# A change to a kernel

A Trainium2 kernel in Tile. Each change is traced through the code before it is run; then its result is given, and at the end why.

## The inputs

From the reference program:

~~~python
D_MODEL = 1024
BATCH = 1
SEQ = 128
DEPTH = 2
DEC_BATCH = 1
DEC_SEQ = 512
PAST_LEN = 128
GRID_W = 64
N_MIXERS = 2
N_CONV_LAYERS = (DEPTH + 1) // 2
N_SSD_LAYERS = DEPTH // 2
CONV_WIDTH = 2 * D_MODEL
CONV_K = 31
SSD_INNER = 2 * D_MODEL
SSD_HEAD_DIM = 64
SSD_HEADS = SSD_INNER // SSD_HEAD_DIM
SSD_GROUPS = 4
D_STATE = 128
SSD_CONV_K = 5
CHUNK = 128
XBC_DIM = SSD_INNER + 2 * SSD_GROUPS * D_STATE
SSD_PROJ_DIM = SSD_INNER + XBC_DIM + 2 * SSD_HEADS
EPS = 1e-6
kernel_name = 'conv_ssd_hybrid_diffusion_step'
_drawn_inputs = setup_inputs
def setup_inputs(seed: int = 0) -> dict:
    key = jax.random.key(seed)
    ks = jax.random.split(key, 32)
    f32 = jnp.float32
    nc, ns = N_CONV_LAYERS, N_SSD_LAYERS
    def nrm(k, shape, s):
        return jax.random.normal(k, shape, f32) * s
    def dt_bias(k):
        dt = jnp.exp(jax.random.uniform(k, (ns, SSD_HEADS), f32, math.log(1e-3), math.log(1e-1)))
        return dt + jnp.log(-jnp.expm1(-dt))
    state_shape = (DEC_BATCH, ns, SSD_HEADS, SSD_HEAD_DIM, D_STATE)
    return {
        'x_prompt': nrm(ks[0], (BATCH, SEQ, D_MODEL), 1.0),
        'x_sample': nrm(ks[1], (DEC_BATCH, DEC_SEQ, D_MODEL), 1.0),
        'state_fwd': nrm(ks[2], state_shape, 0.5),
        'state_bwd': nrm(ks[3], state_shape, 0.5),
        'c': nrm(ks[4], (DEC_BATCH, D_MODEL), 1.0),
        'c_ctx': nrm(ks[5], (D_MODEL,), 1.0),
        'ada_w': nrm(ks[6], (DEPTH, D_MODEL, 3 * D_MODEL), 0.5 * D_MODEL ** -0.5),
        'ada_b': nrm(ks[7], (DEPTH, 3 * D_MODEL), 0.02),
        'norm_g': 1.0 + nrm(ks[8], (DEPTH, D_MODEL), 0.1),
        'conv_w_in': nrm(ks[9], (nc, D_MODEL, 3 * CONV_WIDTH), D_MODEL ** -0.5),
        'conv_b_in': nrm(ks[10], (nc, 3 * CONV_WIDTH), 0.02),
        'conv_w_dw': nrm(ks[11], (nc, CONV_K, CONV_WIDTH), CONV_K ** -0.5),
        'conv_b_dw': nrm(ks[12], (nc, CONV_WIDTH), 0.02),
        'conv_ln_g': 1.0 + nrm(ks[13], (nc, CONV_WIDTH), 0.1),
        'conv_ln_b': nrm(ks[14], (nc, CONV_WIDTH), 0.02),
        'conv_w_out': nrm(ks[15], (nc, CONV_WIDTH, D_MODEL), CONV_WIDTH ** -0.5),
        'ssd_w_in': nrm(ks[16], (ns, D_MODEL, SSD_PROJ_DIM), D_MODEL ** -0.5),
        'ssd_w_conv': nrm(ks[17], (ns, SSD_CONV_K, XBC_DIM), SSD_CONV_K ** -0.5),
        'ssd_b_conv': nrm(ks[18], (ns, XBC_DIM), 0.02),
        'ssd_dt_bias_f': dt_bias(ks[19]),
        'ssd_dt_bias_b': dt_bias(ks[20]),
        'ssd_a_log_f': jnp.log(jax.random.uniform(ks[21], (ns, SSD_HEADS), f32, 1.0, 16.0)),
        'ssd_a_log_b': jnp.log(jax.random.uniform(ks[22], (ns, SSD_HEADS), f32, 1.0, 16.0)),
        'ssd_d': 1.0 + nrm(ks[23], (ns, SSD_HEADS), 0.1),
        'ssd_norm_g': 1.0 + nrm(ks[24], (ns, SSD_INNER), 0.1),
        'ssd_w_out': nrm(ks[25], (ns, SSD_INNER, D_MODEL), SSD_INNER ** -0.5),
        'final_norm_g': 1.0 + nrm(ks[26], (D_MODEL,), 0.1),
    }
def setup_inputs(seed=0):
    import zlib
    import numpy as np
    out = dict(_drawn_inputs(seed))
    spreads = {}
    factors = {'conv_b_in': 8.0, 'conv_b_dw': 6.715, 'conv_ln_b': 8.0, 'ssd_d': 5.682}
    for name, (base, spread) in spreads.items():
        noise = np.random.default_rng([zlib.crc32(name.encode()), seed]).standard_normal(out[name].shape)
        drawn = base * np.exp(spread * noise) if base else spread * noise
        out[name] = jnp.asarray(drawn.astype(out[name].dtype))
    for name, factor in factors.items():
        out[name] = (out[name] * factor).astype(out[name].dtype)
    return out
~~~

## The kernel

This version passes the check below.

~~~python
from contextlib import ExitStack
import concourse.bass as bass
import concourse.tile as tile
from concourse import mybir
from concourse._compat import with_exitstack
F32 = mybir.dt.float32
F32R = mybir.dt.float32r
I32 = mybir.dt.int32
AF = mybir.ActivationFunctionType
ALU = mybir.AluOpType
P = 128
NT = 640
NP = 128
HN = 320
KD = 8
EPS = 1e-6
CK = 31
NH = 32
NG = 4
PW = 642
_C = {}
_n = 0
for _name, _w in (
    ("ng0", 8), ("ng1", 8), ("fg", 8), ("b_in", 48), ("w_dw", 16 * CK), ("b_dw", 16),
    ("ln_g", 16), ("ln_b", 16), ("ada_b", 48), ("cond", 16), ("w_c", 24 * 5), ("b_c", 24),
    ("sn_g", 16), ("dtb", 1), ("alog", 1), ("sel", 2), ("eye", 128), ("d", 32),
):
    _C[_name] = (_n, _n + _w)
    _n += _w
NCST = _n
@with_exitstack
def trunk(ctx: ExitStack, tc: tile.TileContext, a: dict):
    nc = tc.nc
    PSUM = bass.MemoryType.PSUM
    gp = ctx.enter_context(tc.tile_pool(name="gp", bufs=1))
    dr = ctx.enter_context(tc.tile_pool(name="dr", bufs=1, space=bass.MemoryType.DRAM))
    V, S, G, T = nc.vector, nc.scalar, nc.gpsimd, nc.tensor
    cst = gp.tile([P, NCST], F32, name="cst")
    nc.sync.dma_start(out=cst, in_=a["cst"])
    def c(name, i=0, n=1):
        o = _C[name][0] + i
        return cst[:, o : o + n]
    eye = c("eye", 0, 128)
    ones = gp.tile([P, P], F32, name="ones")
    V.memset(ones, 1.0)
    epsb = gp.tile([P, 1], F32, name="epsb")
    V.memset(epsb, EPS)
    x = []
    for k in range(KD):
        t = gp.tile([P, NT], F32, name=f"x{k}")
        nc.sync.dma_start(out=t, in_=a["x"][:, k, :])
        x.append(t)
    def split_w(src, n, sub, pool=gp, bufs=(2, 3, 3)):
        wf = pool.tile([P, 1024], F32, tag="wf", bufs=bufs[0], name="wf")
        nc.sync.dma_start(out=wf[:, :n], in_=src)
        wh = pool.tile([P, 1024], F32R, tag="wh", bufs=bufs[1], name="wh")
        S.copy(out=wh[:, :n], in_=wf[:, :n])
        wl = pool.tile([P, 1024], F32R, tag="wl", bufs=bufs[2], name="wl")
        sub.tensor_sub(out=wl[:, :n], in0=wf[:, :n], in1=wh[:, :n].bitcast(F32))
        return wh, wl
    sc32 = gp.tile([P, KD, 2], F32, name="sc32")
    S.activation(out=sc32, in_=c("cond", 0, 16).rearrange("p (k c) -> p k c", c=2), func=AF.Silu)
    scr = gp.tile([P, KD, 4], F32R, name="scr")
    S.copy(out=scr[:, :, 0:2], in_=sc32)
    V.tensor_sub(out=scr[:, :, 2:4], in0=sc32, in1=scr[:, :, 0:2].bitcast(F32))
    mod = [gp.tile([P, 24, 2], F32, name=f"mod{l}") for l in range(2)]
    def ada_block(l, q, ptile, sub, **kw):
        ps = ptile("ada_ps")
        for kh in range(2):
            wh, wl = split_w(a["w_ada"][l, q, kh], 1024, sub, **kw)
            for k4 in range(4):
                k = kh * 4 + k4
                T.matmul(ps[0:4, 0:256], lhsT=scr[:, k, :], rhs=wh[:, k4 * 256 : k4 * 256 + 256], start=k == 0, stop=False)
                T.matmul(ps[0:4, 0:256], lhsT=scr[:, k, :], rhs=wl[:, k4 * 256 : k4 * 256 + 256], start=False, stop=k == 7)
        row = gp.tile([4, 256], F32, tag="ada_row", bufs=1, name="ada_row")
        V.tensor_copy(out=row, in_=ps[0:4, 0:256])
        ps2 = ptile("ada_ps2")
        for j in range(2):
            T.matmul(ps2[:, 2 * j : 2 * j + 2], lhsT=row[:, j * 128 : j * 128 + 128], rhs=c("sel", 0, 2)[0:4, :], start=True, stop=True)
        for j in range(2):
            V.tensor_scalar(out=mod[l][:, 2 * q + j, :], in0=ps2[:, 2 * j : 2 * j + 2], scalar1=c("ada_b", 24 * l + 2 * q + j), scalar2=None, op0=ALU.add)
    gsc = [gp.tile([P, KD, 2], F32, name=f"gsc{l}") for l in range(2)]
    def ada_scale(l, k):
        V.tensor_scalar(out=gsc[l][:, k, :], in0=mod[l][:, 8 + k, :], scalar1=1.0, scalar2=c(f"ng{l}", k), op0=ALU.add, op1=ALU.mult)
    def dense(ps, wh, wl, wcol, hi, lo, k, first, last):
        ws, wls = wh[:, wcol : wcol + 128], wl[:, wcol : wcol + 128]
        for n, (w, h) in enumerate(((ws, hi), (ws, lo), (wls, hi))):
            for b in range(2):
                T.matmul(ps[:, b, 0:HN], lhsT=w, rhs=h[:, b * HN : b * HN + HN], start=first and n == 0, stop=last and n == 2)
    EVEN = ((0, HN, 0), (HN, NT, 0))
    ODD = ((0, 384, 0), (384, NT, 128))
    def dense_all(ps, wh, wl, tiles, wofs, banks=EVEN):
        nk = len(tiles)
        for b, (t0, t1, at) in enumerate(banks):
            for k, (hi, lo) in enumerate(tiles):
                ws, wls = wh[:, wofs[k] : wofs[k] + 128], wl[:, wofs[k] : wofs[k] + 128]
                for n, (w, t) in enumerate(((ws, hi), (ws, lo), (wls, hi))):
                    T.matmul(ps[:, b, at : at + t1 - t0], lhsT=w, rhs=t[:, t0:t1], start=k == 0 and n == 0, stop=k == nk - 1 and n == 2)
    SEGS = ((0, slice(0, 64)), (1, slice(64, HN)))
    def halves(t):
        return t.rearrange("p (b n) -> p b n", b=2)
    def gated_residual(l, m, ps):
        for cd, sl in SEGS:
            xv = halves(x[m])[:, :, sl]
            V.scalar_tensor_tensor(out=xv, in0=ps[:, :, sl], scalar=mod[l][:, 16 + m, cd : cd + 1], in1=xv, op0=ALU.mult, op1=ALU.add)
    def rms_rstd(tiles, ptile, ttile):
        acc = ttile("rms_acc")
        S.activation(out=acc, in_=tiles[0], func=AF.Square)
        for k in range(1, KD):
            sq = ttile("rms_sq")
            S.activation(out=sq, in_=tiles[k], func=AF.Square)
            V.tensor_add(out=acc, in0=acc, in1=sq)
        rs = ttile("rms_rs")
        for b in range(2):
            ps = ptile("rms_ps")
            T.matmul(ps[:, 0:HN], lhsT=ones, rhs=acc[:, b * HN : b * HN + HN], start=True, stop=True)
            S.activation(out=rs[:, b * HN : b * HN + HN], in_=ps[:, 0:HN], func=AF.Sqrt, scale=1.0 / 1024, bias=epsb)
            V.reciprocal(out=rs[:, b * HN : b * HN + HN], in_=rs[:, b * HN : b * HN + HN])
        return rs
    def hbuf(name, dt=F32R):
        return gp.tile([P, NT], dt, tag="hT", bufs=16, name=name)
    def modulate(l, k, rs, ttile):
        t = ttile("modt")
        V.tensor_mul(out=t, in0=x[k], in1=rs)
        o = ttile("modo") if l else t
        for cd, sl in SEGS:
            tv = halves(t)[:, :, sl]
            ov = tv if l == 0 else halves(o[:, 0:NP] if cd == 0 else o[:, NP:NT])
            V.tensor_scalar(out=ov, in0=tv, scalar1=gsc[l][:, k, cd : cd + 1], scalar2=mod[l][:, k, cd : cd + 1], op0=ALU.mult, op1=ALU.add)
        hi, lo = hbuf("h_hi"), hbuf("h_lo")
        S.copy(out=hi, in_=o)
        V.tensor_sub(out=lo, in0=o, in1=hi.bitcast(F32))
        return hi, lo
    first = {}
    h = []
    pa_ctx = ExitStack()
    pp = pa_ctx.enter_context(tc.tile_pool(name="l0ps", bufs=1, space=PSUM))
    def pada(name):
        return pp.tile([P, 512], F32, tag="ada", bufs=1, name=name)
    def mm(name):
        return pp.tile([P, 2, 512], F32, tag="mm", bufs=2, name=name)
    with tc.tile_pool(name="sp", bufs=1) as sp:
        def stt(name):
            return sp.tile([P, NT], F32, tag="st", bufs=6, name=name)
        rs0 = rms_rstd(x, pada, stt)
        first = [(g, mm(f"u{g}_")) for g in (16, 0)]
        wfirst = []
        for q in range(4):
            kw = dict(pool=sp, bufs=(4, 3, 3))
            ada_block(0, 4 + q, pada, V, **kw)
            ada_block(0, q, pada, V, **kw)
            if q == 0:
                wfirst = [split_w(a["w_in1"][g], 1024, G) for g, _ in first]
            for k in (2 * q, 2 * q + 1):
                ada_scale(0, k)
                h.append(modulate(0, k, rs0, stt))
                for (g, ps), (wh, wl) in zip(first, wfirst):
                    dense(ps, wh, wl, k * 128, *h[k], k, k == 0, k == 7)
    with tc.tile_pool(name="l0", bufs=1) as lp:
        def cs(name, dt=F32):
            return lp.tile([P, NT], dt, tag="cs", bufs=32, name=name)
        s1 = lp.tile([P, NT], F32, name="s1")
        s2 = lp.tile([P, NT], F32, name="s2")
        def in_tile(mt):
            ps = mm(f"u{mt}_")
            wh, wl = split_w(a["w_in1"][mt], 1024, G)
            dense_all(ps, wh, wl, h, [k * 128 for k in range(KD)])
            return ps
        cv = [None] * 16
        eb = []
        for i in range(4):
            t = lp.tile([P, 2, 30], F32, name=f"eb{i}")
            G.memset(t, 0.0)
            eb.append(t)
        def gate(i, psg, psa):
            sg = lp.tile([P, NT], F32, tag="tm", bufs=2, name="sg")
            S.activation(out=halves(sg), in_=psg[:, :, 0:HN], func=AF.Sigmoid, bias=c("b_in", 16 + i))
            v = lp.tile([P, NT], F32, tag="v", bufs=4, name="v")
            V.scalar_tensor_tensor(out=halves(v), in0=psa[:, :, 0:HN], scalar=c("b_in", i), in1=halves(sg), op0=ALU.add, op1=ALU.mult)
            return i, v
        def w_dw(i, tap):
            return c("w_dw", i * CK + tap)
        def rows(t):
            return t.rearrange("p (r w) -> p r w", w=64)
        def conv(items, npool):
            order = sorted((t for t in range(CK) if t != 15), key=lambda t: -abs(t - 15))
            late, taps = order[:npool], order[npool:]
            accp = pp.tile([P, 1536], F32, tag="cva", bufs=1, name="cva")
            accs = [accp[:, n * NT : n * NT + NT] for n in range(len(items))]
            for (i, v), acc in zip(items, accs):
                S.activation(out=acc, in_=v, func=AF.Identity, scale=w_dw(i, 15), bias=c("b_dw", i))
            for tap in taps:
                d = tap - 15
                lo, hi = max(0, -d), min(64, 64 - d)
                for (i, v), acc in zip(items, accs):
                    V.scalar_tensor_tensor(out=rows(acc)[:, :, lo:hi], in0=rows(v)[:, :, lo + d : hi + d], scalar=w_dw(i, tap), in1=rows(acc)[:, :, lo:hi], op0=ALU.mult, op1=ALU.add)
            for (i, v), acc in zip(items, accs):
                out = cv[i]
                e = eb[i % 4]
                S.copy(out=e[:, 0, 14:29], in_=v[:, HN : HN + 15])
                S.copy(out=e[:, 1, 0:15], in_=v[:, 49:64])
                ea = e[:, :, :]
                win = bass.AP(tensor=ea.tensor, offset=ea.offset, ap=[list(ea.ap[0]), [30, 2], [1, 15], [1, 15]])
                wa = w_dw(i, 16)
                wv = bass.AP(tensor=wa.tensor, offset=wa.offset, ap=[list(wa.ap[0]), [-16, 2], [1, 15], [0, 15]])
                pr = lp.tile([P, 2, 15, 15], F32, tag="pr", bufs=1, name="seam")
                G.tensor_tensor(out=pr, in0=win, in1=wv, op=ALU.mult)
                for a0, a1, n in ((0, 8, 7), (0, 4, 4), (0, 2, 2), (0, 1, 1)):
                    G.tensor_add(out=pr[:, :, a0 : a0 + n, :], in0=pr[:, :, a0 : a0 + n, :], in1=pr[:, :, a1 : a1 + n, :])
                tps = []
                for tap in late:
                    d = tap - 15
                    lo, hi = max(0, -d), min(64, 64 - d)
                    tp = lp.tile([P, 10, 51], F32, tag="tp", bufs=3, name="tp")
                    S.activation(out=tp[:, :, 0 : hi - lo], in_=rows(v)[:, :, lo + d : hi + d], func=AF.Copy, scale=w_dw(i, tap))
                    tps.append((tp, lo, hi))
                S.copy(out=out, in_=acc)
                for tp, lo, hi in tps:
                    G.tensor_add(out=rows(out)[:, :, lo:hi], in0=rows(out)[:, :, lo:hi], in1=tp[:, :, 0 : hi - lo])
                oa = out[:, 49:64]
                seam = bass.AP(tensor=oa.tensor, offset=oa.offset, ap=[list(oa.ap[0]), [HN - 49, 2], [1, 15]])
                G.tensor_add(out=seam, in0=seam, in1=pr[:, :, 0, :])
        def ln_sums(i):
            out = cv[i]
            if i == 0:
                G.tensor_copy(out=s1, in_=out)
                S.activation(out=s2, in_=out, func=AF.Square)
            else:
                G.tensor_add(out=s1, in0=s1, in1=out)
                sq = lp.tile([P, NT], F32, tag="tm", bufs=2, name="sq")
                S.activation(out=sq, in_=out, func=AF.Square)
                G.tensor_add(out=s2, in0=s2, in1=sq)
        sz = [None] * 16
        def gated(i):
            if i == 0:
                psg, psa = first[0][1], first[1][1]
            else:
                psg, psa = in_tile(16 + i), in_tile(i)
            return gate(i, psg, psa)
        items = [gated(0), gated(1)]
        for p in range(8):
            nxt = [gated(2 * p + 2), gated(2 * p + 3)] if p < 7 else []
            for i in (2 * p, 2 * p + 1):
                cv[i] = cs(f"cv{i}")
            conv(items, 4 if p < 7 else 0)
            for i in (2 * p, 2 * p + 1):
                ps = in_tile(32 + i)
                sz[i] = cs(f"sz{i}")
                S.activation(out=halves(sz[i]), in_=ps[:, :, 0:HN], func=AF.Silu, bias=c("b_in", 32 + i))
            for i in (2 * p, 2 * p + 1):
                ln_sums(i)
            if p % 2:
                ada_block(0, 8 + p // 2, pada, G)
            items = nxt
        for q in range(8):
            ada_block(1, q, pada, V)
        for k in range(KD):
            ada_scale(1, k)
        mu = lp.tile([P, NT], F32, tag="tm", bufs=2, name="mu")
        rl = lp.tile([P, NT], F32, tag="tm", bufs=2, name="rl")
        for b in range(2):
            sl = slice(b * HN, b * HN + HN)
            p1 = pada("p1")
            T.matmul(p1[:, 0:HN], lhsT=ones, rhs=s1[:, sl], start=True, stop=True)
            p2 = pada("p2")
            T.matmul(p2[:, 0:HN], lhsT=ones, rhs=s2[:, sl], start=True, stop=True)
            S.mul(out=mu[:, sl], in_=p1[:, 0:HN], mul=1.0 / 2048)
            V.tensor_mul(out=rl[:, sl], in0=mu[:, sl], in1=mu[:, sl])
            V.scalar_tensor_tensor(out=rl[:, sl], in0=p2[:, 0:HN], scalar=1.0 / 2048, in1=rl[:, sl], op0=ALU.mult, op1=ALU.subtract)
            V.tensor_scalar(out=rl[:, sl], in0=rl[:, sl], scalar1=0.0, scalar2=None, op0=ALU.max)
            S.activation(out=rl[:, sl], in_=rl[:, sl], func=AF.Sqrt, bias=epsb)
            V.reciprocal(out=rl[:, sl], in_=rl[:, sl])
        yh, yl = [], []
        for i in range(16):
            t = cv[i]
            V.tensor_sub(out=t, in0=t, in1=mu)
            V.tensor_mul(out=t, in0=t, in1=rl)
            S.activation(out=t, in_=t, func=AF.Silu, scale=c("ln_g", i), bias=c("ln_b", i))
            G.tensor_mul(out=sz[i], in0=sz[i], in1=t)
            hi = hbuf("y_hi")
            S.copy(out=hi, in_=sz[i])
            lo = cs("y_lo", F32R)
            V.tensor_sub(out=lo, in0=sz[i], in1=hi.bitcast(F32))
            yh.append(hi)
            yl.append(lo)
        pa_ctx.close()
        po1 = pa_ctx.enter_context(tc.tile_pool(name="o1ps", bufs=1, space=PSUM))
        def mm(name):
            return po1.tile([P, 2, 512], F32, tag="mm", bufs=4, name=name)
        for pi, (m0, nm) in enumerate(((0, 3), (3, 3), (6, 2))):
            pss = [mm(f"o{m0 + j}_") for j in range(nm)]
            for kp in range(8):
                wh, wl = split_w(a[f"w_out1_{pi}"][kp], 2 * nm * 128, G)
                for k2 in range(2):
                    k = 2 * kp + k2
                    for j in range(nm):
                        dense(pss[j], wh, wl, (k2 * nm + j) * 128, yh[k], yl[k], k, k == 0, k == 15)
            for j in range(nm):
                m = m0 + j
                gated_residual(0, m, pss[j])
    pa_ctx.close()
    with tc.tile_pool(name="l1", bufs=1) as lp, tc.tile_pool(name="l1ps", bufs=1, space=PSUM) as pp:
        def pm(name):
            return pp.tile([P, 512], F32, tag="b", bufs=3, name=name)
        def mm(name):
            return pp.tile([P, 2, 512], F32, tag="mm", bufs=2, name=name)
        def t2k(name):
            return lp.tile([P, 656], F32, tag="t2k", bufs=3, name=name)
        def tnt(name):
            return t2k(name)[:, 0:NT]
        rs1 = rms_rstd(x, pm, tnt)
        h = [modulate(1, k, rs1, tnt) for k in range(KD)]
        if "dbg_x1" in a:
            for k in range(KD):
                nc.sync.dma_start(out=a["dbg_x1"][:, k, :], in_=x[k])
        def in_tile(name, src):
            ps = mm(name)
            wh, wl = split_w(src, 1024, V)
            dense_all(ps, wh, wl, h, [k * 128 for k in range(KD)], ODD)
            return ps
        for q in range(8, 12):
            ada_block(1, q, pm, V)
        msk = lp.tile([P, P], I32, name="msk")
        nc.sync.dma_start(out=msk, in_=a["msk"])
        R = slice(0, 64)
        cols1 = [lp.tile([P, P], F32, name=f"cols1_{ch}") for ch in range(5)]
        cols2 = [lp.tile([P, P], F32, name=f"cols2_{ch}") for ch in range(5)]
        decb = lp.tile([P, 64, 5], F32, name="decb")
        acd = dr.tile([64, NT], F32, name="acd")
        decd = dr.tile([64, 5], F32, name="decd")
        if True:
            pdt = in_tile("dt", a["w_dt"])
            def tr(name):
                if name in ("xr", "rp", "e", "q"):
                    return lp.tile([P, NT], F32, tag="yhl", bufs=4, name=name)
                return lp.tile([P, NT], F32, tag="gf", bufs=5, name=name)
            xr, rp, e, q, t, u = (tr(n) for n in ("xr", "rp", "e", "q", "t", "u"))
            xr, rp, e, q, t, u = (z[R, :] for z in (xr, rp, e, q, t, u))
            S.activation(out=xr[:, 0:NP], in_=pdt[R, 0, 0:NP], func=AF.Identity, bias=c("dtb")[R, :])
            S.activation(out=halves(xr[:, NP:NT]), in_=pdt[R, :, 128:384], func=AF.Identity, bias=c("dtb")[R, :])
            V.tensor_scalar(out=rp, in0=xr, scalar1=0.0, scalar2=None, op0=ALU.max)
            V.scalar_tensor_tensor(out=e, in0=xr, scalar=-1.0, in1=xr, op0=ALU.mult, op1=ALU.min)
            S.activation(out=e, in_=e, func=AF.Exp)
            V.tensor_scalar(out=q, in0=e, scalar1=2.0, scalar2=None, op0=ALU.add)
            V.reciprocal(out=q, in_=q)
            V.tensor_mul(out=t, in0=e, in1=q)
            V.tensor_mul(out=t, in0=t, in1=t)
            V.tensor_scalar(out=u, in0=t, scalar1=1.0 / 17, scalar2=None, op0=ALU.mult)
            for n in (15, 13, 11, 9, 7, 5, 3):
                V.scalar_tensor_tensor(out=u, in0=u, scalar=1.0 / n, in1=t, op0=ALU.add, op1=ALU.mult)
            V.tensor_scalar(out=u, in0=u, scalar1=1.0, scalar2=2.0, op0=ALU.add, op1=ALU.mult)
            V.tensor_mul(out=q, in0=q, in1=u)
            V.tensor_mul(out=e, in0=e, in1=q)
            V.tensor_add(out=e, in0=e, in1=rp)
            S.activation(out=u, in_=rp, func=AF.Exp, scale=-1.0)
            V.tensor_mul(out=u, in0=u, in1=q)
            V.tensor_add(out=u, in0=u, in1=rp)
            S.activation(out=u, in_=u, func=AF.Ln)
            V.scalar_tensor_tensor(out=u, in0=xr, scalar=0.0, in1=u, op0=ALU.min, op1=ALU.add)
            an = lp.tile([P, 1], F32, name="an")
            S.activation(out=an[R, :], in_=c("alog")[R, :], func=AF.Exp)
            V.tensor_scalar(out=q, in0=e, scalar1=an[R, :], scalar2=-1.0, op0=ALU.mult, op1=ALU.mult)
            V.memset(t, 1.0)
            t5 = t.rearrange("p (c l) -> p c l", l=128)
            V.memset(t5[0:32, :, 0:1], 0.0)
            V.memset(t5[32:64, :, 127:128], 0.0)
            ac = rp
            V.tensor_tensor_scan(out=ac[0:32, :], data0=t[0:32, :], data1=q[0:32, :], initial=0.0, op0=ALU.mult, op1=ALU.add)
            V.tensor_tensor_scan(out=ac[32:64, ::-1], data0=t[32:64, ::-1], data1=q[32:64, ::-1], initial=0.0, op0=ALU.mult, op1=ALU.add)
            nc.sync.dma_start(out=acd, in_=ac)
            stk1 = tr("stk1")
            stk2 = tr("stk2")
            V.tensor_sub(out=stk1[0:64, :], in0=ac, in1=u)
            ea = xr
            S.activation(out=ea, in_=ac, func=AF.Exp)
            V.tensor_copy(out=stk1[64:128, :], in_=ea)
            a5 = ac.rearrange("p (c l) -> p c l", l=128)
            w5 = t.rearrange("p (c l) -> p c l", l=128)
            V.tensor_sub(out=w5[0:32], in0=a5[0:32, :, 127:128].broadcast_to([32, 5, 128]), in1=a5[0:32])
            V.tensor_sub(out=w5[32:64], in0=a5[32:64, :, 0:1].broadcast_to([32, 5, 128]), in1=a5[32:64])
            S.activation(out=t, in_=t, func=AF.Exp)
            V.tensor_mul(out=stk2[0:64, :], in0=t, in1=e)
            V.tensor_copy(out=stk2[64:128, :], in_=e)
            e5 = ea.rearrange("p (c l) -> p c l", l=128)
            de = lp.tile([P, 5], F32, name="de")
            V.tensor_copy(out=de[0:32, :], in_=e5[0:32, :, 127])
            V.tensor_copy(out=de[32:64, :], in_=e5[32:64, :, 0])
            nc.sync.dma_start(out=decd, in_=de[0:64, :])
            nc.sync.dma_start(out=decb, in_=decd.unsqueeze(0).broadcast_to([P, 64, 5]))
            for ch in range(5):
                for stk, cols in ((stk1, cols1), (stk2, cols2)):
                    pt = pp.tile([P, 512], F32, tag="tr", bufs=1, name="pt")
                    T.transpose(pt[:, 0:128], stk[:, ch * 128 : ch * 128 + 128], eye)
                    S.copy(out=cols[ch], in_=pt[:, 0:128])
        up = []
        for i in range(2):
            t = lp.tile([P, 646], F32, name=f"up{i}")
            G.memset(t[:, 0:2], 0.0)
            G.memset(t[:, 130:132], 0.0)
            G.memset(t[:, 644:646], 0.0)
            up.append(t)
        nup = [0]
        def xbc(name, j, tag, bufs):
            ps = in_tile(name, a["w_xbc"][j])
            u = up[nup[0] % 2]
            nup[0] += 1
            S.copy(out=u[:, 2:130], in_=ps[:, 0, 0:NP])
            S.copy(out=halves(u[:, 132:644]), in_=ps[:, :, 128:384])
            acc = t2k("cacc")[:, 0:PW]
            S.activation(out=acc, in_=u[:, 0:PW], func=AF.Identity, scale=c("w_c", j * 5), bias=c("b_c", j))
            for d in range(1, 5):
                V.scalar_tensor_tensor(out=acc, in0=u[:, d : d + PW], scalar=c("w_c", j * 5 + d), in1=acc, op0=ALU.mult, op1=ALU.add)
            o = lp.tile([P, PW], F32, tag=tag, bufs=bufs, name=name)
            S.activation(out=o, in_=acc, func=AF.Silu)
            return o
        def cofs(ch):
            return 0 if ch == 0 else 2 + ch * 128
        D8 = lambda ap: ap.rearrange("p (h q) -> p h q", h=8)
        def bc64(cols, o):
            return cols[:, o : o + 8].unsqueeze(2).broadcast_to([P, 8, 64])
        grp = {}
        def phase_a(g):
            xt = [lp.tile([P, 512], F32, tag="xt", bufs=10, name=f"xt{g}_{ch}") for ch in range(5)]
            for j in range(4):
                xs = xbc("xs", 4 * g + j, "xs", 1)
                pt = pp.tile([P, 512], F32, tag="tr", bufs=1, name="ptx")
                for ch in range(4):
                    T.transpose(pt[:, ch * 128 : ch * 128 + 128], xs[:, cofs(ch) : cofs(ch) + 128], eye)
                for ch in range(4):
                    S.copy(out=xt[ch][:, j * 128 : j * 128 + 128], in_=pt[:, ch * 128 : ch * 128 + 128])
                pt = pp.tile([P, 512], F32, tag="tr", bufs=1, name="ptx4")
                T.transpose(pt[:, 0:128], xs[:, cofs(4) : cofs(4) + 128], eye)
                S.copy(out=xt[4][:, j * 128 : j * 128 + 128], in_=pt[:, 0:128])
                yield
            B = xbc("B", 16 + g, "bc", 2)
            Bt = lp.tile([P, 5, 128], F32, tag="Bt", bufs=1, name="Bt")
            for c0, c1 in ((0, 4), (4, 5)):
                pt = pp.tile([P, 512], F32, tag="tr", bufs=1, name="ptb")
                for ch in range(c0, c1):
                    T.transpose(pt[:, (ch - c0) * 128 : (ch - c0) * 128 + 128], B[:, cofs(ch) : cofs(ch) + 128], eye)
                S.copy(out=Bt[:, c0:c1, :], in_=pt[:, 0 : (c1 - c0) * 128].rearrange("p (c n) -> p c n", n=128))
            yield
            C = xbc("C", 20 + g, "bc", 2)
            grp[g] = (xt, B, Bt, C, None)
            yield
        def chunk_cols(t, ch):
            if ch == 0:
                return halves(t)[:, :, 0:64]
            o = HN * ((ch - 1) // 2) + 64 + 128 * ((ch - 1) % 2)
            return t[:, o : o + 128]
        last_tr = {}
        def phase_z(g):
            hold = ExitStack()
            xt, B, Bt, C, _ = grp[g]
            zs = [lp.tile([P, 512], F32, tag="zs", bufs=5, name=f"zs{g}_{ch}") for ch in range(5)]
            for hf in range(2):
                ws = [split_w(a["w_z"][2 * g + hf, kh], 1024, V) for kh in range(2)]
                for ch in range(5):
                    ps = pm("pz")
                    if g and ch == 0 and hf == 0:
                        hold.enter_context(tc.issue_after(last_tr[g - 1].ins))
                    for k in range(KD):
                        wh, wl = ws[k // 4]
                        o = (k % 4) * 256
                        for n, (st, mv) in enumerate(((h[k][0], wh), (h[k][0], wl), (h[k][1], wh))):
                            T.matmul(ps[:, 0:256], lhsT=st[:, ch * 128 : ch * 128 + 128], rhs=mv[:, o : o + 256], start=k == 0 and n == 0, stop=k == 7 and n == 2)
                    hold.close()
                    S.activation(out=zs[ch][:, hf * 256 : hf * 256 + 256], in_=ps[:, 0:256], func=AF.Silu)
                    if ch % 2:
                        yield
                yield
            grp[g] = (xt, B, Bt, C, zs)
        def phase_b(g):
            xt, B, Bt, C, _ = grp[g]
            o8 = 8 * g
            sf, sb = {}, {}
            for st, key, c0 in ((sf, "st_f", 1), (sb, "st_b", 4)):
                st[c0] = lp.tile([P, 512], F32, tag="st", bufs=7, name=f"{key}{c0}")
                nc.sync.dma_start(out=st[c0], in_=a[key][g])
            def chunk_state(ch, back):
                xw = lp.tile([P, 512], F32, tag="xw", bufs=2, name="xw")
                G.tensor_mul(out=D8(xw), in0=D8(xt[ch]), in1=bc64(cols2[ch], 32 * back + o8))
                ps = pp.tile([P, 512], F32, tag="b", bufs=3, name="pst")
                T.matmul(ps, lhsT=Bt[:, ch, :], rhs=xw, start=True, stop=True)
                return ps
            def chain(step, back):
                st = sb if back else sf
                ch = 4 - step if back else 1 + step
                nx = ch - 1 if back else ch + 1
                ps = chunk_state(ch, back)
                st[nx] = lp.tile([P, 512], F32, tag="st", bufs=7, name="stn")
                dec = decb[:, 32 * back + o8 : 32 * back + o8 + 8, ch].unsqueeze(2).broadcast_to([P, 8, 64])
                G.tensor_mul(out=D8(st[nx]), in0=D8(st[ch]), in1=dec)
                V.tensor_add(out=st[nx], in0=st[nx], in1=ps)
            def final_prompt(back):
                ps = chunk_state(0, back)
                o = lp.tile([P, 512], F32, tag="st", bufs=7, name="stp")
                S.copy(out=o, in_=ps)
                nc.sync.dma_start(out=a["o_st"][back, g], in_=o)
            ssq = lp.tile([P, 5], F32, tag="ssq", bufs=2, name="ssq")
            def chunk_y(ch):
                l0 = cofs(ch)
                gfs = []
                for hq in range(2):
                    gf = lp.tile([P, 4, 128], F32, tag="gf", bufs=5, name="gf")
                    gb = lp.tile([P, 4, 128], F32, tag="gf", bufs=5, name="gb")
                    for gt, o in ((gf, o8 + 4 * hq), (gb, 32 + o8 + 4 * hq)):
                        nc.sync.dma_start(out=gt, in_=acd[o : o + 4, ch * 128 : ch * 128 + 128].unsqueeze(0).broadcast_to([P, 4, 128]))
                        G.tensor_sub(out=gt, in0=gt, in1=cols1[ch][:, o : o + 4].unsqueeze(2).broadcast_to([P, 4, 128]))
                    V.copy_predicated(out=gf, mask=msk.unsqueeze(1).broadcast_to([P, 4, 128]), data=gb)
                    S.activation(out=gf, in_=gf, func=AF.Exp)
                    gfs.append(gf)
                pcb = pp.tile([P, 512], F32, tag="b", bufs=3, name="pcb")
                T.matmul(pcb[:, 0:128], lhsT=B[:, l0 : l0 + 128], rhs=C[:, l0 : l0 + 128], start=True, stop=True)
                for gf in gfs:
                    V.tensor_mul(out=gf, in0=gf, in1=pcb[:, 0:128].unsqueeze(1).broadcast_to([P, 4, 128]))
                cbd = lp.tile([P, 1], F32, tag="cbd", bufs=2, name="cbd")
                junk = lp.tile([P, 128], F32, tag="junk", bufs=1, name="junk")
                V.scalar_tensor_tensor(out=junk, in0=pcb[:, 0:128], scalar=1.0, in1=eye, op0=ALU.mult, op1=ALU.mult, accum_out=cbd)
                co = lp.tile([P, 8], F32, tag="co", bufs=2, name="co")
                V.scalar_tensor_tensor(out=co, in0=cols2[ch][:, 96 + o8 : 104 + o8], scalar=cbd, in1=c("d", o8, 8), op0=ALU.mult, op1=ALU.add)
                y = lp.tile([P, 512], F32, tag="y", bufs=2, name="y")
                G.tensor_mul(out=D8(y), in0=D8(xt[ch]), in1=co.unsqueeze(2).broadcast_to([P, 8, 64]))
                py = pp.tile([P, 512], F32, tag="b", bufs=3, name="py")
                for hh in range(8):
                    T.matmul(py[:, hh * 64 : hh * 64 + 64], lhsT=gfs[hh // 4][:, hh % 4, :], rhs=xt[ch][:, hh * 64 : hh * 64 + 64], start=True, stop=True)
                V.tensor_add(out=y, in0=y, in1=py)
                if ch:
                    for st, o in ((sf, 64 + o8), (sb, 96 + o8)):
                        po = pp.tile([P, 512], F32, tag="b", bufs=3, name="po")
                        T.matmul(po, lhsT=C[:, l0 : l0 + 128], rhs=st[ch], start=True, stop=True)
                        yo = lp.tile([P, 512], F32, tag="yo", bufs=2, name="yo")
                        V.tensor_mul(out=D8(yo), in0=D8(po), in1=bc64(cols1[ch], o))
                        G.tensor_add(out=y, in0=y, in1=yo)
                zs = grp[g][4]
                V.tensor_mul(out=zs[ch], in0=zs[ch], in1=y)
                sq = lp.tile([P, 512], F32, tag="yo", bufs=2, name="ysq")
                S.activation(out=sq, in_=zs[ch], func=AF.Square, accum_out=ssq[:, ch : ch + 1])
            for s in range(3):
                chain(s, 0)
                yield
            for back in range(2):
                final_prompt(back)
            yield
            for s, ch in enumerate((4, 3, 2, 1, 0)):
                if s < 3:
                    chain(s, 1)
                chunk_y(ch)
                yield
            zs = grp[g][4]
            S.activation(out=ssq, in_=ssq, func=AF.Sqrt, scale=1.0 / 512, bias=epsb)
            V.reciprocal(out=ssq, in_=ssq)
            for ch in range(5):
                S.activation(out=zs[ch], in_=zs[ch], func=AF.Copy, scale=ssq[:, ch : ch + 1])
            yh, yl = [], []
            for j in range(4):
                gj = c("sn_g", 4 * g + j)
                if g < 3:
                    hi = lp.tile([P, NT], F32R, tag="yhl", bufs=4, name="yh")
                    lo = lp.tile([P, NT], F32R, tag="yhl", bufs=4, name="yl")
                else:
                    hi, lo = hbuf("yh"), hbuf("yl")
                for c0, c1 in ((0, 4), (4, 5)):
                    pt = pp.tile([P, 512], F32, tag="tr", bufs=1, name="pty")
                    n = (c1 - c0) * 128
                    for ch in range(c0, c1):
                        last_tr[g] = T.transpose(pt[:, (ch - c0) * 128 : (ch - c0) * 128 + 128], zs[ch][:, j * 128 : j * 128 + 128], eye)
                    for ch in range(c0, c1):
                        pv = pt[:, (ch - c0) * 128 : (ch - c0) * 128 + 128]
                        ho, lw = chunk_cols(hi, ch), chunk_cols(lo, ch)
                        if ch == 0:
                            pv = halves(pv)
                        S.activation(out=ho, in_=pv, func=AF.Copy, scale=gj)
                        V.scalar_tensor_tensor(out=lw, in0=pv, scalar=gj, in1=ho.bitcast(F32), op0=ALU.mult, op1=ALU.subtract)
                yh.append(hi)
                yl.append(lo)
                yield
            grp[g] = (yh, yl)
        def out2(g):
            yh, yl = grp[g]
            for hf in range(2):
                tiles = [(yh[2 * hf + k], yl[2 * hf + k]) for k in range(2)]
                for mq in range(2):
                    wh, wl = split_w(a["w_out2"][g, hf, mq], 1024, V)
                    for j in range(4):
                        m = 4 * mq + j
                        ps = mm("o2")
                        dense_all(ps, wh, wl, tiles, [k * 512 + j * 128 for k in range(2)])
                        gated_residual(1, m, ps)
                        if j % 2:
                            yield
        def drive(main, other, most=99):
            for _ in main:
                if most:
                    next(other, None)
                    most -= 1
        def rest(*gens):
            for g in gens:
                for _ in g:
                    pass
        bs = [phase_b(g) for g in range(NG)]
        rest(phase_a(0))
        for g in range(NG):
            drive(phase_z(g), bs[g], 4)
            if g < 3:
                drive(phase_a(g + 1), bs[g])
                rest(bs[g], out2(g))
            else:
                rest(bs[g], out2(g))
        rs2 = rms_rstd(x, pm, tnt)
        for k in range(KD):
            o = t2k("fo")[:, 0:NT]
            V.scalar_tensor_tensor(out=o, in0=x[k], scalar=c("fg", k), in1=rs2, op0=ALU.mult, op1=ALU.mult)
            nc.sync.dma_start(out=a["o_y"][:, k, :], in_=o)
def layout(inp):
    import numpy as np
    f = {k: np.asarray(v) for k, v in inp.items()}
    con = np.ascontiguousarray
    z = {}
    xa = np.concatenate([f["x_prompt"].reshape(2, 64, 1024), f["x_sample"].reshape(2, 256, 1024)], axis=1)
    z["x"] = con(xa.reshape(NT, KD, P).transpose(2, 1, 0))
    z["w_ada"] = con(f["ada_w"].reshape(2, 2, 4, P, 12, 256).transpose(0, 4, 1, 3, 2, 5)).reshape(2, 12, 2, P, 1024)
    z["w_in1"] = con(f["conv_w_in"][0].reshape(KD, P, 48, 128).transpose(2, 1, 0, 3)).reshape(48, P, 1024)
    wo = f["conv_w_out"][0].reshape(8, 2, P, 1024)
    for i, (m0, nm) in enumerate(((0, 3), (3, 3), (6, 2))):
        z[f"w_out1_{i}"] = con(wo[:, :, :, m0 * 128 : (m0 + nm) * 128].transpose(0, 2, 1, 3)).reshape(8, P, 2 * nm * 128)
    wi = f["ssd_w_in"][0]
    z["w_xbc"] = con(wi[:, 2048:5120].reshape(KD, P, 24, 128).transpose(2, 1, 0, 3)).reshape(24, P, 1024)
    z["w_z"] = con(wi[:, 0:2048].reshape(2, 4, P, 8, 256).transpose(3, 0, 2, 1, 4)).reshape(8, 2, P, 1024)
    wd = np.zeros((KD, P, 128), np.float32)
    wd[:, :, 0:64] = wi[:, 5120:5184].reshape(KD, P, 64)
    z["w_dt"] = con(wd.transpose(1, 0, 2)).reshape(P, 1024)
    z["w_out2"] = con(f["ssd_w_out"][0].reshape(4, 2, 2, P, 2, 512).transpose(0, 1, 4, 3, 2, 5)).reshape(4, 2, 2, P, 1024)
    for k, n in (("st_f", "state_fwd"), ("st_b", "state_bwd")):
        z[k] = con(f[n][0, 0].reshape(NG, 8, 64, 128).transpose(0, 3, 1, 2)).reshape(NG, P, 512)
    cs = np.zeros((P, NCST), np.float32)
    def put(name, arr):
        lo, hi = _C[name]
        cs[: arr.shape[0], lo:hi] = arr
    def cols(v):
        return v.reshape(-1, P).T
    put("ng0", cols(f["norm_g"][0]))
    put("ng1", cols(f["norm_g"][1]))
    put("fg", cols(f["final_norm_g"]))
    put("b_in", cols(f["conv_b_in"][0]))
    put("w_dw", f["conv_w_dw"][0].reshape(CK, 16, P).transpose(2, 1, 0).reshape(P, 16 * CK))
    put("b_dw", cols(f["conv_b_dw"][0]))
    put("ln_g", cols(f["conv_ln_g"][0]))
    put("ln_b", cols(f["conv_ln_b"][0]))
    put("ada_b", f["ada_b"].reshape(48, P).T)
    put("cond", np.stack([f["c_ctx"].reshape(KD, P).T, f["c"][0].reshape(KD, P).T], axis=-1).reshape(P, 16))
    put("w_c", f["ssd_w_conv"][0].reshape(5, 24, P).transpose(2, 1, 0).reshape(P, 120))
    put("b_c", cols(f["ssd_b_conv"][0]))
    put("sn_g", cols(f["ssd_norm_g"][0]))
    put("dtb", np.concatenate([f["ssd_dt_bias_f"][0], f["ssd_dt_bias_b"][0]])[:, None])
    put("alog", np.concatenate([f["ssd_a_log_f"][0], f["ssd_a_log_b"][0]])[:, None])
    sel = np.zeros((4, 2), np.float32)
    sel[0, 0] = sel[1, 1] = sel[2, 0] = sel[3, 1] = 1.0
    put("sel", sel)
    put("eye", np.eye(P, dtype=np.float32))
    put("d", np.broadcast_to(f["ssd_d"][0][None, :], (P, NH)))
    z["cst"] = cs
    z["msk"] = np.tril(np.ones((P, P), np.int32), -1)
    return z
OUTS = {"o_y": (P, KD, NT), "o_st": (2, NG, P, 512)}
def unlayout(o_y, o_st):
    import numpy as np
    y = np.ascontiguousarray(o_y.transpose(2, 1, 0)).reshape(2, HN, 1024)
    st = np.ascontiguousarray(o_st.reshape(2, NG, P, 8, 64).transpose(0, 1, 3, 4, 2)).reshape(2, 1, 1, NH, 64, 128)
    return (
        np.ascontiguousarray(y[:, :64]).reshape(1, NP, 1024),
        np.ascontiguousarray(y[:, 64:]).reshape(1, NT - NP, 1024),
        st[0],
        st[1],
    )
def kernel(**inputs):
    import concourse.bacc as bacc
    from concourse.bass_utils import run_bass_kernel_spmd
    nc = bacc.Bacc("TRN2", target_bir_lowering=False, num_devices=1)
    arrays = layout(inputs)
    aps = {}
    for n, v in arrays.items():
        aps[n] = nc.dram_tensor(n, v.shape, mybir.dt.from_np(v.dtype), kind="ExternalInput").ap()
    for n, s in OUTS.items():
        aps[n] = nc.dram_tensor(n, s, F32, kind="ExternalOutput").ap()
    with tile.TileContext(nc) as tc:
        trunk(tc, aps)
    r = run_bass_kernel_spmd(nc, [arrays], core_ids=[0])
    return unlayout(*(r.results[0][n] for n in OUTS))
~~~

## The check

Each version is built for the chip and then run in the instruction-level simulator with its race detector on. The run must end, and the outputs must be finite and agree with the reference within bounds. A version can fail by a data race, a semaphore race, a deadlock, NaN or inf, wrong values, a read of memory that it has not written, or a refusal by the build. The simulator fills memory that was never written with NaN and refuses most reads of bytes that still belong to an earlier tile. Tile gives a tile its slot at its first write; tiles of one tag take their slots in the order in which the code first writes them, while other ready work may be reordered; a deadlock over slots is found when the kernel is built. The race detector takes semaphore waits and drains, with what follows from them, as order. Queue order serves between TensorE's matmuls and transposes, except in the row-tile case below; on another engine it does not order a compute instruction's write after an earlier compute instruction's read, whatever the distance. It also counts as data races, when nothing orders them, two engines on one PSUM bank and 32-partition quadrant, reads included; two matmuls from different row tiles of one tiling mode into one bank and quadrant; and two Pool instructions in which different Q7 cores both read or both write the same 16 partitions, the cores being counted from each operand's start partition. A wait on an engine's compute instruction covers its earlier compute instructions. Most reads of SBUF or PSUM bytes last written under another tensor's name are refused, padding included.

## Change 1, to the kernel above

~~~diff
--- before.py
+++ after.py
@@ -136,7 +136,7 @@
     pa_ctx = ExitStack()
     pp = pa_ctx.enter_context(tc.tile_pool(name="l0ps", bufs=1, space=PSUM))
     def pada(name):
-        return pp.tile([P, 512], F32, tag="ada", bufs=1, name=name)
+        return pp.tile([P, 2, 512], F32, tag="mm", bufs=2, name=name)[:, 0, :]
     def mm(name):
         return pp.tile([P, 2, 512], F32, tag="mm", bufs=2, name=name)
     with tc.tile_pool(name="sp", bufs=1) as sp:
@@ -185,8 +185,7 @@
         def conv(items, npool):
             order = sorted((t for t in range(CK) if t != 15), key=lambda t: -abs(t - 15))
             late, taps = order[:npool], order[npool:]
-            accp = pp.tile([P, 1536], F32, tag="cva", bufs=1, name="cva")
-            accs = [accp[:, n * NT : n * NT + NT] for n in range(len(items))]
+            accs = [pp.tile([P, 1024], F32, tag="cva", bufs=2, name="cva")[:, 0:NT] for _ in items]
             for (i, v), acc in zip(items, accs):
                 S.activation(out=acc, in_=v, func=AF.Identity, scale=w_dw(i, 15), bias=c("b_dw", i))
             for tap in taps:
@@ -238,20 +237,19 @@
                 psg, psa = in_tile(16 + i), in_tile(i)
             return gate(i, psg, psa)
         items = [gated(0), gated(1)]
-        for p in range(8):
-            nxt = [gated(2 * p + 2), gated(2 * p + 3)] if p < 7 else []
-            for i in (2 * p, 2 * p + 1):
-                cv[i] = cs(f"cv{i}")
-            conv(items, 4 if p < 7 else 0)
-            for i in (2 * p, 2 * p + 1):
-                ps = in_tile(32 + i)
-                sz[i] = cs(f"sz{i}")
-                S.activation(out=halves(sz[i]), in_=ps[:, :, 0:HN], func=AF.Silu, bias=c("b_in", 32 + i))
-            for i in (2 * p, 2 * p + 1):
-                ln_sums(i)
-            if p % 2:
-                ada_block(0, 8 + p // 2, pada, G)
-            items = nxt
+        for i in range(16):
+            if i < 14:
+                items.append(gated(i + 2))
+            cv[i] = cs(f"cv{i}")
+            conv([items[i]], 4 if i < 14 else 0)
+            if i % 2:
+                for j in (i - 1, i):
+                    ps = in_tile(32 + j)
+                    sz[j] = cs(f"sz{j}")
+                    S.activation(out=halves(sz[j]), in_=ps[:, :, 0:HN], func=AF.Silu, bias=c("b_in", 32 + j))
+            ln_sums(i)
+            if i % 4 == 3:
+                ada_block(0, 8 + i // 4, pada, G)
         for q in range(8):
             ada_block(1, q, pada, V)
         for k in range(KD):
~~~

### Trace

1. The diff, hunk by hunk.
- Hunk 1: `pada` leaves tag "ada" (one bank, `bufs=1`) and returns bank 0 of a `[P, 2, 512]` tile of tag "mm" in pool `l0ps`, `bufs=2`. Touched: `rms_ps`, `ada_ps`, `ada_ps2`, `p1`, `p2`, which now share two slots with `u16_`, `u0_` and every `in_tile` result.
- Hunk 2: the accumulator tag "cva" goes from one `[P, 1536]` tile to one `[P, 1024]` tile per item, `bufs=2`, sliced `[:, 0:NT]`.
- Hunk 3: the loop over 8 pairs becomes a loop over 16 channel tiles. Touched: `items`, tags "v" (4 slots), "tm", "cs" (32 slots), "tp", "pr", the buffers `eb[i % 4]`, `sz`, and the index of `ada_block(0, ...)`.

2. PSUM space in `l0ps`. The Trainium skill, page "PSUM — Partial Sum Buffer", gives 8 banks of 2 KiB per partition, 16384 bytes.
Before: "ada" 2048, "mm" 2 × 4096 = 8192, "cva" 1536 × 4 = 6144; total 16384.
After: "mm" 8192, "cva" 2 × 1024 × 4 = 8192; total 16384, which is 8 banks.
The pool fits to the byte, and no third "mm" slot exists.

3. Tag "mm", first uses. `rs0 = rms_rstd(x, pada, stt)` takes two tiles:
- b = 0: `ps = ptile("rms_ps")`, written by `T.matmul(ps[:, 0:HN], lhsT=ones, ...)` with `start=True`, read by the `Sqrt` activation. Slot 0.
- b = 1: the same, slot 1.
Each is read over the columns just written, 0:320 of bank 0, and is released after its activation. `first = [(g, mm(f"u{g}_")) for g in (16, 0)]` only names two tiles; a slot is given at the first write, so neither holds one yet.

4. Trip q = 0 of the prologue loop. Order of first writes in tag "mm":
- `ada_block(0, 4, ...)`: `ada_ps` (rows 0:4, columns 0:256), released after `V.tensor_copy(out=row, in_=ps[0:4, 0:256])`; then `ada_ps2` (columns 0:4), released after the two `V.tensor_scalar` reads.
- `ada_block(0, 0, ...)`: the same two tiles again.
- k = 0: `dense(ps, wh, wl, k * 128, *h[k], k, k == 0, k == 7)` writes `u16_` first, then `u0_`.
Is a slot free for each? The four ada tiles are short-lived and their readers depend only on weights and `scr`, so `u16_` and `u0_` get the two slots. `h[0]` needs `mod[0][:, 8, :]` (block 4, index 2·4 + 0) and `mod[0][:, 0, :]` (block 0), both written in this trip. k = 1 needs indices 9 and 1, also from this trip. After q = 0 both slots of "mm" are held, with 2 of 8 contraction steps accumulated.

5. When are `u16_` and `u0_` released? Their last writes are at k = 7 in trip q = 3. Their readers are in `gate(0, psg, psa)`, reached through `psg, psa = first[0][1], first[1][1]`: the `Sigmoid` activation reads `psg[:, :, 0:HN]` and `V.scalar_tensor_tensor` reads `psa[:, :, 0:HN]`. A release depends on all accessors, so both slots stay taken until every k from 2 to 7 has been accumulated and read.

6. Trip q = 1. `ada_block(0, 5, pada, ...)` starts with `ps = ptile("ada_ps")`, now tag "mm". Its first matmul needs a slot, and the code writes it after `u16_` and `u0_`, so those two hold their slots before it. Can either be freed without this block? The chain runs:
- the release of `u16_` needs `dense` at k = 2;
- `dense` at k = 2 reads `h[2]`, from `modulate(0, 2, rs0, stt)`;
- `modulate` reads `gsc[0][:, 2, :]` and `mod[0][:, 2, :]`;
- `ada_scale(0, 2)` reads `mod[0][:, 10, :]`, written by block 5 (index 2·5 + 0) in `V.tensor_scalar(out=mod[l][:, 2 * q + j, :], in0=ps2[...])`;
- that read needs `ada_ps2`, which needs `row`, which needs `ada_ps` of block 5;
- `ada_ps` needs a slot of "mm".
`u0_` has the same chain through `h[2]`. Three tiles of a two-slot tag must be live together, and the cycle is closed.

7. Could reordering escape it? The six remaining ada blocks of the prologue would have to take their slots before `u16_` and `u0_` hold both. Tiles of one tag are first written in code order, and the code order is `u16_`, `u0_` (q = 0, k = 0), then `ada_ps` of block 5. In the passing version `ada_ps` had its own tag and bank, so this order placed no constraint on it. With the shared tag the cycle holds on every schedule.

8. Hunk 2, operands. `acc` is 640 fp32 columns, 2560 bytes, over banks 0 and 1 of its tile. ScalarE writes all of it with the `Identity` activation before VectorE reads `rows(acc)`. Each tap has one PSUM tensor input, `in1`, while `v` is in SBUF; the dtype is 4 bytes. `S.copy(out=out, in_=acc)` reads the same 640 columns, and columns 640:1024 are never read. Each accumulator now has whole banks to itself. The removed single tile took with it only the waits between the two items sharing bank 1.

9. Hunk 3, indices. `items` starts with 0 and 1; trip 0 appends `gated(2)`, trip 7 appends `gated(9)`, trip 13 appends `gated(15)`, trips 14 and 15 append nothing. So `items[i]` is channel i throughout. `npool` is 0 for i = 14, 15, matching the old p = 7. `sz[j]` is written at odd i for j = i − 1, i, covering 0 to 15. `ada_block(0, 8 + i // 4, ...)` at i = 3, 7, 11, 15 gives blocks 8 to 11, equal to the old `8 + p // 2` at p = 1, 3, 5, 7.

10. Hunk 3, slots. Tag "v": at trip i the tiles i, i + 1, i + 2 are live, 3 of 4. Tag "cs": 16 `cv` and 16 `sz` fill 32 slots, the count unchanged; each `y_lo` follows the last read of `cv[i]`. Tag "tp": four tiles in three slots, and tile 4 waits on the first `G.tensor_add`, which needs `S.copy(out=out, in_=acc)`, an instruction that needs no "tp" slot; these lines are untouched by the diff. `p1` and `p2` take one "mm" slot each and are released by `S.mul` and `V.scalar_tensor_tensor`. `ln_sums(i)` reads `cv[i]` after `conv` writes it.

11. Weighing. PSUM fits exactly, so a refusal for space is not expected. Hunks 2 and 3 show legal operands and matching indices. The one fault found is the slot cycle of steps 5 to 7: two accumulators hold both "mm" slots from q = 0 until after q = 3, while block 5 needs a slot to produce the input of k = 2. It is certain on every schedule and comes before any simulation, so the build is expected to report a deadlock over slots.

Verdict before the run: it deadlocks (chance of passing: 3 in 100).

### Result

The version deadlocked.

~~~text
DeadlockException: Deadlock detected!
Tile wh_310 (needed by I-311, InstTensorCopy from kernel.py::57) is waiting for a slot of tag 'wh' (without tag= or offset=, a tile's tag is its name) of pool 'sp' (bufs=3); all of that tag's slots are held by wh_260, wh_274, wh_296.
Tile ada_ps_257 (needed by I-264, InstMatmult from kernel.py::73) is waiting for a slot of tag 'mm' of pool 'l0ps' (bufs=2); all of that tag's slots are held by u0__130, u16__129.
Tile wh_675 (needed by I-676, InstTensorCopy from kernel.py::57) is waiting for a slot of tag 'wh' (without tag= or offset=, a tile's tag is its name) of pool 'gp' (bufs=3); all of that tag's slots are held by wh_205, wh_211, wh_620.
Tile wf_422 (needed by I-423, InstDMACopy from kernel.py::55) is waiting for a slot of tag 'wf' (without tag= or offset=, a tile's tag is its name) of pool 'sp' (bufs=4); all of that tag's slots are held by wf_308, wf_372, wf_386, wf_408.
Tile wf_787 (needed by I-788, InstDMACopy from kernel.py::55) is waiting for a slot of tag 'wf' (without tag= or offset=, a tile's tag is its name) of pool 'gp' (bufs=2); all of that tag's slots are held by wf_673, wf_732.
Tile modt_579 (needed by I-580, InstTensorTensor from kernel.py::124) is waiting for a slot of tag 'st' of pool 'sp' (bufs=6); all of that tag's slots are held by modt_330, modt_351, modt_444, modt_465, modt_558, rms_rs_120.
If the tiles on a line above must be live at the same time, raise bufs= for their tag or give some of them another tag.
  line 684, in kernel: with tile.TileContext(nc) as tc:
~~~

## Trying a fix

Step 6 found it: `ada_ps_257`, needed by I-264, waits for tag 'mm' (bufs=2) while `u0__130` and `u16__129` hold both slots. `pada` needs a slot outside 'mm' in the prologue; 'cva' is idle there, and a third 'mm' slot would exceed PSUM.

~~~diff
--- before.py
+++ after.py
@@ -137,5 +137,5 @@
     pp = pa_ctx.enter_context(tc.tile_pool(name="l0ps", bufs=1, space=PSUM))
     def pada(name):
-        return pp.tile([P, 2, 512], F32, tag="mm", bufs=2, name=name)[:, 0, :]
+        return pp.tile([P, 1024], F32, tag="cva", bufs=2, name=name)[:, 0:512]
     def mm(name):
         return pp.tile([P, 2, 512], F32, tag="mm", bufs=2, name=name)
~~~

Block 5 takes a 'cva' slot, so h[2] no longer depends on a release of `u16_` or `u0_`. PSUM stays at 8192 + 8192 bytes. The new risk is `pada` tiles meeting accumulators: each accumulator is released by `S.copy(out=out, in_=acc)` inside its own `conv`, before any later `pada` tile in code order, and `ada_ps`, `ada_ps2`, `p1` and `p2` have short lives. A fault in the 16-trip loop that the deadlock hid is the remaining doubt. Chance of passing: 92 in 100.

The patched version passed the check.

The patched version passed, in the simulator and not on a chip: `pada` needs a slot outside "mm" in the prologue, and 'cva' serves. The patch cures the fault. It gives up the sharing of "mm", also for the later blocks, `p1` and `p2`, which now take turns with the accumulators. A helper on 'cva' for the prologue alone was another place, and it was not run. No run tested hunks 2 and 3 alone.

## Why change 1 failed

Rule (Tile's slot order, as the check states it): tiles of one tag are first written in code order. A slot returns only after its tile's last accessor. A tile therefore deadlocks when every slot of its tag is held by tiles written before it whose last accessors need its result. The earlier kernel was protected by the separate tag "ada", whose bank no long-running accumulator used.

On a chip. The build stops while the instructions are being ordered, so no program exists and nothing reaches a chip.

The trace in hindsight. Step 6 decided it and holds. Step 7's reliance on code order within a tag is borne out by the named holders. The 16384 bytes of step 2 recount correctly, and the build reached scheduling without a space refusal. Steps 8 to 10 were not run in the failing version. The last sentence of step 8 is false in its "only": the single tile with `bufs=1` also made each pair's first write wait for both `S.copy(out=out, in_=acc)` reads of the pair before, while with two slots the next accumulator can start with the previous one still in use. The patched version keeps the per-channel loop and the `[P, 1024]` accumulators, and the simulator accepted them. It moves every `pada` tile to 'cva'.

To carry over. When a change gives a tile, in PSUM or SBUF, the tag of tiles that stay live for long, count the tiles of that tag live at each first write in code order. Then check whether the tile left waiting produces an input that the slot holders still need.
